# A change to a kernel

A Trainium2 kernel in Tile. Each change is traced through the code before it is run; then its result is given, and at the end why.

## The inputs

From the reference program:

~~~python
D_MODEL = 1024
BATCH = 1
SEQ = 1024
DEPTH = 1
MLA_HEADS = 8
QK_NOPE = 64
QK_ROPE = 32
V_HEAD = 64
Q_LORA = 256
KV_LORA = 128
ROPE_THETA = 10000.0
Q_BLOCK = 128
MLA_WIDTH = MLA_HEADS * V_HEAD
RWKV_HEADS = 8
RWKV_HEAD = 64
RWKV_WIDTH = RWKV_HEADS * RWKV_HEAD
DECAY_LORA = 64
A_LORA = 64
GATE_LORA = 128
GN_EPS = 64e-5
N_BRANCHES = 2
MIX_WIDTH = MLA_WIDTH + RWKV_WIDTH
FFN_HIDDEN = 2816
CONV_WIDTH = 3
NORM_EPS = 1e-6
MLA_COLS = Q_LORA + KV_LORA + QK_ROPE
RWKV_COLS = 3 * RWKV_WIDTH + A_LORA + 2 * DECAY_LORA + 2 * GATE_LORA
GATE_COLS = N_BRANCHES * D_MODEL
IN_COLS = MLA_COLS + RWKV_COLS + GATE_COLS
kernel_name = "hybrid_mla_rwkv7_gated_encoder"
~~~

The reference program's inputs, by name, type and shape:

~~~text
x: float32 [1, 1024, 1024]
positions: int32 [1, 1024]
norm_mix_g: float32 [1, 1024]
w_in: float32 [1, 1024, 4448]
b_gate: float32 [1, 2, 1024]
q_a_norm_g: float32 [1, 256]
kv_a_norm_g: float32 [1, 128]
w_uq: float32 [1, 256, 768]
w_ukv: float32 [1, 128, 1024]
qn_norm_g: float32 [1, 64]
qr_norm_g: float32 [1, 32]
kn_norm_g: float32 [1, 64]
kr_norm_g: float32 [1, 32]
shift_mu: float32 [1, 2, 1984]
w0: float32 [1, 2, 512]
w2: float32 [1, 2, 64, 512]
a0: float32 [1, 512]
a2: float32 [1, 64, 512]
g2: float32 [1, 2, 128, 512]
k_k: float32 [1, 512]
k_a: float32 [1, 512]
r_k: float32 [1, 8, 64]
ln_x_g: float32 [1, 512]
ln_x_b: float32 [1, 512]
w_o: float32 [1, 1024, 1024]
w_merge: float32 [1, 1024, 1024]
norm_ffn_g: float32 [1, 1024]
w_ffn_gate: float32 [1, 1024, 2816]
w_ffn_up: float32 [1, 1024, 2816]
ffn_conv_w: float32 [1, 3, 2816]
ffn_conv_b: float32 [1, 2816]
w_ffn_down: float32 [1, 2816, 1024]
~~~

## The kernel

This version passes the check below. Parts that the changes do not touch are left out, as marked.

~~~python
import math
from contextlib import ExitStack
import numpy as np
import concourse.bass as bass
import concourse.tile as tile
from concourse import mybir
from concourse._compat import with_exitstack
F32 = mybir.dt.float32
R = mybir.dt.float32r
I32 = mybir.dt.int32
AF = mybir.ActivationFunctionType
ALU = mybir.AluOpType
AX_X = mybir.AxisListType.X
PSUM = bass.MemoryType.PSUM
DRAM = bass.MemoryType.DRAM
D = 1024
T = 1024
FFN = 2816
NF = FFN // 128
NCH = 16
C = 64
NPAIR = 4
DECAY = math.exp(-0.5)
GN_EPS = 64e-5
EPS = 1e-6
GROUPS = ((0, 6), (6, 12), (12, 17), (17, 22))
C_ID, C_B64, C_ONE, C_CTR, C_B16, C_MF, C_TI = 0, 128, 256, 384, 512, 640, 768
C_FREQ = 1280
C_EPS = 1281
C_GNE = 1282
C_KKB = 1283
NCONST = 1284
KK_SHIFT = 22
SC_BUFS = 2
NG_A = 8
# ... lines 36 to 45 stand in the diff
    ("gmix", 8), ("bgate", 16), ("mp", 16), ("mn", 16), ("gqa", 2), ("gkva", 1), ("gqn", 1), ("gkn", 1),
    ("gq1", 1), ("gq2", 1), ("gkr", 1), ("w0f", 4), ("w0b", 4), ("a0", 4), ("kk", 4), ("ka", 4), ("rk", 4),
    ("lng", 4), ("lnb", 4), ("gffn", 8), ("cw0", NF), ("cw1", NF), ("cw2", NF), ("cb", NF),
)
VOFF = {}
_o = 0
for _n, _w in VSPEC:
    VOFF[_n] = _o
    _o += _w
NVEC = _o
T_CQ, T_CKV, T_L1, T_L2, T_GF, T_GB, T_RKV, T_GATE = 0, 2, 3, 4, 5, 6, 7, 19
NT_IN = 35
@with_exitstack
def block_kernel(ctx: ExitStack, tc: tile.TileContext, a):
    nc = tc.nc
    V, S, G = nc.vector, nc.scalar, nc.gpsimd
    mult, add, sub = ALU.mult, ALU.add, ALU.subtract
    H = (slice(0, 64), slice(64, 128))
    NOSYNC = mybir.DependencyInfo(mybir.DependencyClass.NoSync, mybir.DependencyReason.DATA)
    def pool(name, bufs=1, side="left", space=bass.MemoryType.SB):
        return tc.tile_pool(name=name, bufs=bufs, side=side, space=space, reuse_waits="tile")
    def psum(name, bufs=1, side="left"):
        return tc.tile_pool(name=name, bufs=bufs, side=side, space=PSUM, reuse_waits="tile")
    cp = ctx.enter_context(pool("cp"))
    dr = ctx.enter_context(tc.tile_pool(name="dr", bufs=1, space=DRAM))
    SETS = {AF.Exp: "natural_log_exp_and_others", AF.Ln: "natural_log_exp_and_others", AF.Sigmoid: "sigmoid_and_others",
            AF.Tanh: "sigmoid_and_others", AF.Sin: "trig_and_small", AF.Silu: "silu_and_others"}
    cur = {"set": None, "load": None, "group": []}
    def act(out, in_, func, **kw):
        name = SETS.get(func)
        if name is None:
            return S.activation(out, in_, func, **kw)
        if name != cur["set"]:
            ld = S.preload_act_table_set(name)
            for g in cur["group"]:
                tc.add_manual_dep(ld.ins, g.ins.name, NOSYNC, reason="table set order")
            if cur["load"] is not None and not cur["group"]:
                tc.add_manual_dep(ld.ins, cur["load"].ins.name, NOSYNC, reason="table set order")
            cur.update(set=name, load=ld, group=[])
        i = S.activation(out, in_, func, **kw)
        tc.add_manual_dep(i.ins, cur["load"].ins.name, NOSYNC, reason="table set order")
        cur["group"].append(i)
        return i
# ... lines 89 to 92 left out
    ident = cst[:, C_ID:C_ID + 128]
    b64 = cst[:, C_B64:C_B64 + 128]
    ones = cst[:, C_ONE:C_ONE + 128]
    ctr = cst[:, C_CTR:C_CTR + 128]
# ... lines 97 to 100 left out
    def vc(name, i=0, rows=slice(0, 128)):
        o = VOFF[name] + i
        return vec[rows, o:o + 1]
    def dt(name, shape):
        return dr.tile(shape, F32, name=name)
    d_gate = [dt(f"d_gate{j}", [128, T]) for j in range(16)]
    d_gl = [dt(f"d_gl{d}", [128, T]) for d in range(2)]
    d_rw = {q: [dt(f"d_{q}{p}", [128, T]) for p in range(NPAIR)]
            for q in ("r", "k", "v", "kk", "nb", "s0", "s1", "bo")}
    d_qh = [dt(f"d_qh{h}", [96, T]) for h in range(8)]
    d_ql = [dt(f"d_ql{h}", [96, T]) for h in range(8)]
# ... lines 112 to 119 left out
    def halves(n=T):
        return [slice(i, i + 512) for i in range(0, n, 512)]
    def split(x, hi, lo, eng=None):
        S.copy(hi, x)
        (eng or G).tensor_tensor(out=lo, in0=x, in1=hi.bitcast(F32), op=sub)
    wpool = {}
    def wload(src, n, tag="w"):
        wp = wpool[0]
        raw = wp.tile([128, n], F32, tag="wraw", name=f"{tag}raw")
        nc.sync.dma_start(raw, src)
        hi = wp.tile([128, n], R, tag="whi", name=f"{tag}hi")
        lo = wp.tile([128, n], R, tag="wlo", name=f"{tag}lo")
        split(raw, hi, lo)
        return hi, lo
    def mm3(ps, wh, wl, xs, first=True, last=True):
        n = len(xs)
        for k, (xh, xl) in enumerate(xs):
            ws = slice(k * 128, (k + 1) * 128)
            for hs in halves():
                nc.tensor.matmul(ps[:, hs], wh[:, ws], xh[:, hs], start=(first and k == 0), stop=False)
                nc.tensor.matmul(ps[:, hs], wh[:, ws], xl[:, hs], start=False, stop=False)
            for hs in halves():
                nc.tensor.matmul(ps[:, hs], wl[:, ws], xh[:, hs], start=False, stop=(last and k == n - 1))
    def mm32(ps, w, x, first=True, last=True):
        for hs in halves():
            nc.tensor.matmul(ps[:, hs], w, x[:, hs], start=first, stop=last)
    def rsqrt_(out, ss, scale, bias):
        act(out, ss, AF.Ln, scale=scale, bias=bias)
        act(out, out, AF.Exp, scale=-0.5)
    scb_ = ExitStack()
    cbp = scb_.enter_context(pool("cbp"))
    smask = cbp.tile([128, 512], F32, name="smask")
    G.memset(smask, 1.0)
    G.memset(smask.rearrange("p (c t) -> p c t", t=C)[:, :, 0:1], 0.0)
    TTt = [cbp.tile([128, NCH, C], F32, name=f"TT{d}") for d in range(2)]
    for d in range(2):
        G.memset(TTt[d], 0.0)
    saR = ExitStack()
    psA = saR.enter_context(psum("psA", 2, "right"))
    hp = saR.enter_context(pool("hp", side="right"))
    hh = hp.tile([128, 8, T], R, name="hh")
    hl = hp.tile([128, 8, T], R, name="hl")
    wpool[0] = saR.enter_context(pool("wpa", 2, side="right"))
# ... lines 163 to 165 left out
    psm = saL.enter_context(psum("psm", 2))
    def mid():
        return psm.tile([128, T], F32, tag="m2", name="m2")
    with pool("xp") as xp:
        xt = xp.tile([128, 8, T], F32, name="xt")
        ss = mid()
        for k in range(8):
            nc.sync.dma_start(xt[:, k, :], a["xT"][k * 128:(k + 1) * 128, :])
            sq = xp.tile([128, T], F32, tag="xsq", name="xsq", bufs=2)
            S.activation(sq, xt[:, k, :], AF.Square)
# ... lines 176 to 183 left out
    ap_ = saL.enter_context(pool("ap"))
    tp = saL.enter_context(pool("tp", 3))
    c0 = ap_.tile([128, 16], F32, name="c0")
    om, on = VOFF["mp"], VOFF["mn"]
    V.tensor_tensor(out=c0, in0=vec[:, om:om + 16], in1=vec[:, on:on + 16], op=add)
    V.tensor_scalar(c0, c0, -1.0, 1.0, op0=mult, op1=add)
    ka1 = ap_.tile([128, 4], F32, name="ka1")
    oka = VOFF["ka"]
    V.tensor_scalar(ka1, vec[:, oka:oka + 4], -1.0, 1.0, op0=mult, op1=add)
    gqs = ap_.tile([128, 3], F32, name="gqs")
    for i, n in enumerate(("gqn", "gq1", "gq2")):
        V.tensor_scalar(gqs[:, i:i + 1], vc(n), 1.0 / math.sqrt(96.0), None, op0=mult)
    def tt(n, bufs=None, tag="tp"):
# ... lines 197 to 199 left out
        ps = big()
        mm3(ps, wh, wl, hx)
        return ps
    def shift(ps, i, out):
        S.activation(out, ps, AF.Identity, scale=c0[:, i:i + 1])
        V.scalar_tensor_tensor(out=out[:, 1:], in0=ps[:, :-1], scalar=vc("mp", i), in1=out[:, 1:], op0=mult, op1=add)
        V.scalar_tensor_tensor(out=out[:, :-1], in0=ps[:, 1:], scalar=vc("mn", i), in1=out[:, :-1], op0=mult, op1=add)
    def normed(tiles, wts, gains, n, outs):
        ssq = mid()
        for i, t in enumerate(tiles):
            sq = tt("sq")
            S.activation(sq, t, AF.Square)
# ... lines 212 to 218 left out
    def rotary_tables():
        posi = tp.tile([128, T], I32, tag="tp", name="posi")
        nc.sync.dma_start(posi, a["pos"].to_broadcast([128, T]))
# ... lines 222 to 225 left out
        for dst, off, fin in ((sinT, 0.0, 0.0), (cosT, 0.25, 0.5 * math.pi)):
            kq = tt("kq")
            V.tensor_scalar(kq, ang, 1.0 / (2 * math.pi), off, op0=mult, op1=add)
            V.tensor_scalar(kq, kq, magic, -magic, op0=add, op1=add)
            src = ang
            rest = 2 * math.pi
            for bits in (8, 8, 8, 24):
                if bits == 24:
                    cc = float(np.float32(rest))
                else:
                    m, e = math.frexp(rest)
                    cc = math.ldexp(math.floor(m * 2 ** bits), e - bits)
                rest -= cc
                V.scalar_tensor_tensor(out=dst, in0=kq, scalar=-cc, in1=src, op0=mult, op1=add)
                src = dst
            pi_ = 3.1415925
            if fin:
                V.tensor_scalar(dst, dst, fin, pi_, op0=add, op1=ALU.min)
                V.tensor_scalar(dst, dst, -pi_, None, op0=ALU.max)
            else:
                V.tensor_scalar(dst, dst, pi_, -pi_, op0=ALU.min, op1=ALU.max)
# ... lines 247 to 250 left out
        ps = inproj(T_CQ + i)
# ... lines 252 to 254 left out
    ps = inproj(T_CKV)
    ckv = tt("ckv", bufs=3, tag="cq")
    S.copy(ckv, ps)
# ... lines 258 to 264 left out
    cqh = ap_.tile([128, 2, T], R, name="cqh")
    cql = ap_.tile([128, 2, T], R, name="cql")
# ... lines 267 to 269 left out
    ckh = ap_.tile([128, T], R, name="ckh")
    ckl = ap_.tile([128, T], R, name="ckl")
    split(ckv, ckh, ckl, V)
    def key_rope():
        kro = slice(64, 128)
        sq = tt("sqk")
        S.activation(sq[kro, :], l2[kro, :], AF.Square)
        ssq = mid()
        for hs in halves():
# ... lines 279 to 282 left out
        V.scalar_tensor_tensor(out=kr[kro, :], in0=l2[kro, :], scalar=vc("gkr", 0, kro), in1=rs[kro, :], op0=mult, op1=mult)
        A_, B_ = slice(64, 96), slice(96, 128)
        ka, kb = tt("ka", 2, "hi"), tt("kb", 2, "lo")
        V.tensor_tensor(out=ka[A_, :], in0=kr[A_, :], in1=cosT[A_, :], op=mult)
        V.tensor_tensor(out=kb[A_, :], in0=kr[B_, :], in1=sinT[B_, :], op=mult)
        V.tensor_tensor(out=ka[A_, :], in0=ka[A_, :], in1=kb[A_, :], op=sub)
        V.tensor_tensor(out=ka[B_, :], in0=kr[B_, :], in1=cosT[B_, :], op=mult)
        V.tensor_tensor(out=kb[B_, :], in0=kr[A_, :], in1=sinT[A_, :], op=mult)
        V.tensor_tensor(out=ka[B_, :], in0=ka[B_, :], in1=kb[B_, :], op=add)
        krh = tp.tile([128, T], R, tag="tp", name="krh")
        krl = tp.tile([128, T], R, tag="tp", name="krl")
        split(ka[kro, :], krh[kro, :], krl[kro, :], V)
        for dst, src in ((d_krh, krh), (d_krl, krl)):
            nc.sync.dma_start(dst[0:16, :], src[64:80, :].bitcast(F32))
            nc.sync.dma_start(dst[16:32, :], src[96:112, :].bitcast(F32))
# ... lines 298 to 302 left out
    def hilo(x):
        hi = tp.tile([128, T], R, tag="hi", name="hi", bufs=2)
        lo = tp.tile([128, T], R, tag="lo", name="lo", bufs=2)
# ... lines 306 to 310 left out
        ps = mid()
# ... lines 312 to 315 left out
        ps = mid()
        mm3(ps, wh, wl, [(ckh, ckl)])
        return ps
    def mla_nope(j):
        for up, g, dh, dl in ((up_q, gqs[:, 0:1], d_qh, d_ql), (up_k, vc("gkn"), d_kh, d_kl)):
# ... lines 321 to 324 left out
            for dst, src in ((dh, hi), (dl, lo)):
                for i in range(2):
                    nc.sync.dma_start(dst[2 * j + i][0:64, :], src[64 * i:64 * i + 64, :].bitcast(F32))
    def mla_rope():
        qs = []
        for i in range(2):
            ps = up_q(4 + i)
            q = tt("q1", 3, "cq")
            S.copy(q, ps)
            qs.append(q)
        normed(qs, b16, [gqs[:, 1:2], gqs[:, 2:3]], 32.0, qs)
        q1, q2 = qs
        for half, (x, y, op) in enumerate(((q1, q2, sub), (q2, q1, add))):
            o, t = tt("o"), tt("t")
            V.tensor_tensor(out=o, in0=x, in1=cosT, op=mult)
            G.tensor_tensor(out=t, in0=y, in1=sinT, op=mult)
            V.tensor_tensor(out=o, in0=o, in1=t, op=op)
            hi, lo = hilo(o)
            for dst, src in ((d_qh, hi), (d_ql, lo)):
                for h in range(8):
                    nc.sync.dma_start(dst[h][64 + 16 * half:80 + 16 * half, :], src[16 * h:16 * h + 16, :].bitcast(F32))
    def mla_v():
        wh, wl = wload(a["w_uv"], 512)
        for kt in range(0, 8, 2):
            ps = mid()
            for j in range(2):
                ks = slice((kt + j) * 128, (kt + j + 1) * 128)
                o = ps[:, j * 512:(j + 1) * 512]
                nc.tensor.matmul(o, ckh[:, ks], wh, start=True, stop=False)
                nc.tensor.matmul(o, ckl[:, ks], wh, start=False, stop=False)
                nc.tensor.matmul(o, ckh[:, ks], wl, start=False, stop=True)
            hi = tp.tile([128, T], R, tag="hi", name="vhi", bufs=2)
            lo = tp.tile([128, T], R, tag="lo", name="vlo", bufs=2)
            S.copy(hi, ps)
            V.tensor_tensor(out=lo, in0=ps, in1=hi.bitcast(F32), op=sub)
            for dst, src in ((d_vh, hi), (d_vl, lo)):
                for j in range(2):
                    nc.sync.dma_start(dst[:, :, kt + j, :].rearrange("a p c -> p a c"),
                                      src[:, j * 512:(j + 1) * 512].bitcast(F32).rearrange("p (a c) -> p a c", a=4))
    def rw_in(p):
        rt, kt, vt = tt("rt", 1, "rt"), tt("kt", 1, "kt"), tt("vt", 1, "vt")
        shift(inproj(T_RKV + 3 * p), 4 + p, rt)
        nc.sync.dma_start(d_rw["r"][p], rt)
        shift(inproj(T_RKV + 3 * p + 1), 8 + p, kt)
        shift(inproj(T_RKV + 3 * p + 2), 12 + p, vt)
        nc.sync.dma_start(d_rw["v"][p], vt)
        return rt, kt, vt
    def rw_prep(p, rt, kt, vt):
        cs = slice(p * 128, (p + 1) * 128)
        at = tt("at", 1, "at")
        for dst, wt, src, bias, key in (
            (at, a2w[0:64, cs], l1[0:64, :], vc("a0", p), None),
            (None, a2w[64:128, cs], l1[64:128, :], vc("w0f", p), "s0"),
            (None, w2b[:, cs], l2[0:64, :], vc("w0b", p), "s1"),
        ):
            ps = mid()
            mm32(ps, wt, src)
            if dst is None:
                dst = tt("sg")
            act(dst, ps, AF.Sigmoid, bias=bias)
            if key:
                nc.sync.dma_start(d_rw[key][p], dst)
        sq = tt("sq")
        S.activation(sq, kt, AF.Square, scale=vc("kk", p))
# ... lines 389 to 392 left out
        act(nr, nr, AF.Ln, scale=float(2.0 ** KK_SHIFT))
        act(nr, nr, AF.Exp, scale=-0.5, bias=kkb)
        kk = tt("kk")
        V.scalar_tensor_tensor(out=kk, in0=kt, scalar=vc("kk", p), in1=nr, op0=mult, op1=mult)
        nc.sync.dma_start(d_rw["kk"][p], kk)
        nb = tt("nb")
        V.scalar_tensor_tensor(out=nb, in0=at, scalar=-1.0, in1=kk, op0=mult, op1=mult)
        nc.sync.dma_start(d_rw["nb"][p], nb)
        kf = tt("kf")
        S.activation(kf, at, AF.Identity, scale=vc("ka", p), bias=ka1[:, p:p + 1])
        G.tensor_tensor(out=kf, in0=kf, in1=kt, op=mult)
        nc.sync.dma_start(d_rw["k"][p], kf)
        rk = tt("rk")
        V.scalar_tensor_tensor(out=rk, in0=rt, scalar=vc("rk", p), in1=kf, op0=mult, op1=mult)
# ... lines 407 to 409 left out
        V.tensor_tensor(out=bo, in0=bs, in1=vt, op=mult)
        nc.sync.dma_start(d_rw["bo"][p], bo)
    def gates_gen(j, gp):
        wh, wl = wload(a["w_in"][T_GATE + j], 1024)
        ps = big()
        for k in range(8):
            mm3(ps, wh[:, k * 128:(k + 1) * 128], wl[:, k * 128:(k + 1) * 128], hx[k:k + 1], k == 0, k == 7)
            if k < 7:
                yield 1280
        for hs in halves():
            gt = gp.tile([128, 512], F32, tag="gt", name="gt", bufs=1)
            S.activation(gt, ps[:, hs], AF.Identity, bias=vc("bgate", j))
            nc.sync.dma_start(d_gate[j][:, hs], gt)
        yield 1280
    def gates(j0, j1, gp):
        for j in range(j0, j1):
            for _ in gates_gen(j, gp):
                pass
    for p in range(NPAIR):
# ... lines 429 to 435 left out
        gates(p * NG_A // 4, (p + 1) * NG_A // 4, tp)
    for d in range(2):
        gl = tt("gl")
        shift(inproj(T_GF + d), 2 + d, gl)
        act(gl, gl, AF.Sigmoid)
        nc.sync.dma_start(d_gl[d], gl)
    saL.close()
    sb = ExitStack()
    pw = sb.enter_context(psum("pw"))
    wk = sb.enter_context(pool("wk"))
    def v3(t):
        return t.rearrange("p (c t) -> p c t", t=C)
    def scb():
        return pw.tile([128, 512], F32, tag="sc", name="sc", bufs=SC_BUFS)
    def ctb():
        return pw.tile([128, 2, C], F32, tag="ct", name="ct", bufs=CT_BUFS)
    HT = (slice(0, 512), slice(512, 1024))
    DS = (slice(0, 8), slice(8, 16))
# ... lines 454 to 538 stand in the diff
            nt, nj = 31 - s, s // 2 + 1
            tm = wk.tile([128, 32, 16], F32, tag="tm", name="tm")
            V.tensor_tensor(out=tm[:, 0:nt, 0:nj], in0=IN[:, s, s + 1:32][:, :, None].to_broadcast([128, nt, nj]),
                            in1=Ti[:, s, 0:nj][:, None, :].to_broadcast([128, nt, nj]), op=mult)
            V.tensor_tensor(out=Ti[:, s + 1:32, 0:nj], in0=Ti[:, s + 1:32, 0:nj], in1=tm[:, 0:nt, 0:nj], op=add)
        Tq = wk.tile([128, 16, 32], F32, tag="tm", name="Tq")
        S.copy(Tq, Ti.rearrange("p t j -> p j t"))
        dT = dr.tile([2, 2, 16, 2 * NCH, 32], F32, tag="dT", name="dT", bufs=2)
        dU = dr.tile([2, 32, 2 * NCH, 16], F32, tag="dU", name="dU", bufs=2)
        for h in range(2):
            for b in range(2):
                i0 = (h * 2 + b) * 32
# ... lines 551 to 569 stand in the diff
            for b in range(2):
                r0 = h * 64 + b * 32
# ... lines 572 to 578 stand in the diff
        for c in range(NCH):
            for h in range(2):
                ia, ib = slice(h * 64, h * 64 + 32), slice(h * 64 + 32, h * 64 + 64)
                nc.tensor.matmul(p3[ib, c], NM[ia, c, 32:64], U[ia, :, c, :], start=True, stop=True)
        for h in range(2):
            ib = slice(h * 64 + 32, h * 64 + 64)
            for i in range(2):
                (S.copy if i else V.tensor_copy)(Y[ib].rearrange("p c (j q) -> p c j q", q=2)[:, :, :, i], p3[ib, :, i, :])
        yield "y", 1300
        ps = scb()
        p3 = ps.rearrange("p (c t) -> p c t", t=32)
        for c in range(NCH):
            for h in range(2):
                ia, ib = slice(h * 64, h * 64 + 32), slice(h * 64 + 32, h * 64 + 64)
                nc.tensor.matmul(p3[ia, c], Y[ib, c, :], TT[ib, c, 32:64], start=True, stop=True)
# ... lines 594 to 605 stand in the diff
        def chunk_out(i, Sp, sa):
            ct = ctb()
            for d, hs in each():
# ... lines 609 to 615 stand in the diff
        for i in range(8):
            fin = w == 1 and i == 7
            first = Sc is None
            ct = ctb()
            for d, hs in each():
                nc.tensor.matmul(ct[hs, d, :], AK[hs, 8 * d + i, 0:64], V2[hs, 8 * d + i, :], start=(d == 0),
# ... lines 622 to 628 stand in the diff
                chunk_out(*o_late)
            if not first and not fin:
                sm = wk.tile([128, 2, C], F32, tag="sm", name="sm", bufs=2)
                V.tensor_tensor(out=sm, in0=Sc, in1=pcv[:, :, i:i + 1].to_broadcast([128, 2, C]), op=mult)
            yield 0
            ct = ctb()
            for d, hs in each():
                nc.tensor.matmul(ct[hs, d, :], TT[hs, 8 * d + i, :], rh[hs, d, :], start=(d == 0), stop=(d == 1))
            sa = wk.tile([128, 2, C], F32, tag="sa", name="sa", bufs=3)
            V.tensor_copy(sa, ct)
            yield 0
            Sp = Sc
            if not fin:
                ct = ctb()
                for d, hs in each():
                    nc.tensor.matmul(ct[hs, d, :], BT[hs, 8 * d + i, 64:128], V2[hs, 8 * d + i, :], start=(d == 0), stop=False)
                for d, hs in each():
                    nc.tensor.matmul(ct[hs, d, :], BT[hs, 8 * d + i, 0:64], sa[hs, d, :], start=False, stop=(d == 1))
                Sc = wk.tile([128, 2, C], F32, tag="Sc", name="Sc", bufs=3)
                if first:
                    V.tensor_copy(Sc, ct)
                else:
                    V.tensor_tensor(out=Sc, in0=ct, in1=sm, op=add)
            o_late = (i, Sp, sa)
            yield 0
        state["S"] = Sc
        chunk_out(*o_late)
    def gnorm(p, w, osb):
        if w == 0:
            state["ob"] = wk.tile([128, T], F32, tag="ob", name="ob")
        ob = state["ob"]
        for d in range(2):
            hs = HT[w ^ d]
            g2 = wk.tile([128, 128], F32, tag="g2", name="g2")
            nc.sync.dma_start(g2, a["g2"][:, d, p * 128:(p + 1) * 128])
            bo = wk.tile([128, 512], F32, tag="gbo", name="gbo")
            nc.sync.dma_start(bo, d_rw["bo"][p][:, hs])
            gl = wk.tile([128, 512], F32, tag="ggl", name="ggl")
            nc.sync.dma_start(gl, d_gl[d][:, hs])
            sq = wk.tile([128, 512], F32, tag="gy", name="gsq", bufs=2)
            S.activation(sq, osb[:, d, :], AF.Square)
            yield 0
            ps = scb()
            nc.tensor.matmul(ps, b64, sq, start=True, stop=True)
            rs = wk.tile([128, 512], F32, tag="grs", name="grs")
            rsqrt_(rs, ps, 1.0 / 64, gneps)
            V.scalar_tensor_tensor(out=rs, in0=osb[:, d, :], scalar=vc("lng", p), in1=rs, op0=mult, op1=mult)
            y = wk.tile([128, 512], F32, tag="gy", name="gy", bufs=2)
            V.scalar_tensor_tensor(out=y, in0=rs if d == 0 else rs[:, ::-1], scalar=vc("lnb", p), in1=bo, op0=add, op1=add)
            yield 853
            ps = scb()
            nc.tensor.matmul(ps, g2, gl, start=True, stop=True)
            if w == 0:
                V.tensor_tensor(out=ob[:, hs], in0=ps, in1=y, op=mult)
            else:
                V.tensor_tensor(out=y, in0=ps, in1=y, op=mult)
                G.tensor_tensor(out=ob[:, hs], in0=ob[:, hs], in1=y, op=add)
            yield 853
        if w == 1:
            nc.sync.dma_start(d_ob[p], ob)
    wk0 = sb.enter_context(pool("wk0"))
# ... lines 690 to 736 stand in the diff
        V.tensor_scalar(vh[:, 4 * i:4 * i + 4, 64:128], z, 0.0, 1.0, op0=mult, op1=add)
        V.tensor_scalar(vl[:, 4 * i:4 * i + 4, 64:128], z, 0.0, None, op0=mult)
    def maxima(h):
        qh, kh = qk[h % 2]
        mx2 = at.tile([128, 8, 2], F32, tag="mx2", name="mx2", bufs=2)
        for qt in range(8):
            for i2, hs in enumerate(halves()):
                ps = pv.tile([128, 512], F32, tag="st", name="mxp", bufs=3)
                nc.tensor.matmul(ps, qh[0:96, qt * 128:(qt + 1) * 128], kh[0:96, hs], start=True, stop=True)
                V.tensor_reduce(out=mx2[:, qt, i2:i2 + 1], in_=ps, axis=AX_X, op=ALU.max)
                yield 213
        mx = at.tile([128, 8], F32, tag="mx", name="mx", bufs=2)
        V.tensor_tensor(out=mx, in0=mx2[:, :, 0], in1=mx2[:, :, 1], op=ALU.max)
        yield 0
        pm = pv.tile([128, 512], F32, tag="st", name="pm", bufs=3)
        nc.tensor.transpose(pm[0:8, 0:128], mx, ident)
        mr = at.tile([8, 128], R, tag="mr", name="mr", bufs=2)
        S.activation(mr, pm[0:8, 0:128], AF.Copy, scale=-1.0)
        dm = dr.tile([8, 128], F32, tag="dm", name="dm", bufs=2)
        nc.sync.dma_start(dm, mr.bitcast(F32))
        nc.sync.dma_start(qh[96:97, :].bitcast(F32), dm.rearrange("a b -> (a b)")[None, :])
        yield 213
    def load_h(h):
        qh, kh = qk[h % 2]
        nc.sync.dma_start(qh[0:96, :].bitcast(F32), d_qh[h])
# ... lines 762 to 768 stand in the diff
        for dst, src in ((vh, d_vh), (vl, d_vl)):
            for i in range(2):
                nc.sync.dma_start(dst[:, ks, 128 * i:128 * i + 64].bitcast(F32), src[p, :, ks, 64 * i:64 * i + 64])
    def attention():
        load_h(0)
        yield 0
        yield from maxima(0)
        for part in range(2):
            load_l(0, part)
            load_v(0, part)
        late = []
        po = {}
        oa = {}
        def values(h, q2, kt, ph, pl):
            p, i = h // 2, h % 2
            own, oth = H[i], H[1 - i]
            vs = slice(64 * i, 64 * i + 128)
            qs = HT[q2]
            if kt == 0:
                po[0] = pv.tile([128, 512], F32, tag="pv", name="po")
                if i == 0 and q2 == 0:
                    oa[0] = at.tile([128, T], F32, tag="oa", name="oa")
            nc.tensor.matmul(po[0], vh[:, kt, vs], ph, start=(kt == 0), stop=False)
            nc.tensor.matmul(po[0], vh[:, kt, vs], pl, start=False, stop=False)
            nc.tensor.matmul(po[0], vl[:, kt, vs], ph, start=False, stop=(kt == 7))
            if kt == 7:
                rc = at.tile([128, 512], F32, tag="rc", name="rc")
                act(rc[own, :], po[0][oth, :], AF.Ln)
                act(rc[own, :], rc[own, :], AF.Exp, scale=-1.0)
                V.tensor_tensor(out=oa[0][own, qs], in0=po[0][own, :], in1=rc[own, :], op=mult)
                if i == 1 and q2 == 1:
                    nc.sync.dma_start(d_oa[p], oa[0])
            if i == 1 and q2 == 1 and kt % 4 == 3 and p < NPAIR - 1:
                load_v(p + 1, kt // 4)
        for h in range(8):
            qh, kh = qk[h % 2]
            nxt = maxima(h + 1) if h < 7 else iter(())
            done = 0
            for q2 in range(2):
                qs = HT[q2]
# ... lines 809 to 817 stand in the diff
                    pl = at.tile([128, 512], R, tag="pl", name="pl", bufs=PH_BUFS)
                    split(pe, ph, pl)
                    if q2 == 1 and kt % 4 == 3 and h < 7:
                        load_l(h + 1, kt // 4)
                    cost = 640
                    late.append((h, q2, kt, ph, pl))
                    step = q2 * 8 + kt
                    if step == 0 and h < 7:
                        load_h(h + 1)
                    while done < min(18, 18 * (step - 3) // 9):
                        cost += next(nxt, 0)
                        done += 1
                    yield cost
                    if len(late) > LAG:
                        values(*late.pop(0))
                        yield 640
        while late:
            values(*late.pop(0))
# ... lines 836 to 875 stand in the diff
        gn = gnorm(p, w, osb)
        next(gn)
    for _ in att:
        next(gn, None)
    for _ in gn:
        pass
    sb.close()
    scb_.close()
    psc = ctx.enter_context(psum("psc", 4))
    wpool[0] = ctx.enter_context(pool("wpc", 2))
    def big4():
        return psc.tile([128, T], F32, tag="b4", name="b4")
    xp2 = ctx.enter_context(pool("xp2"))
    x2 = xp2.tile([128, 8, T], F32, name="x2")
    for j in range(8):
        nc.sync.dma_start(x2[:, j, :], a["xT"][j * 128:(j + 1) * 128, :])
    with ExitStack() as sc2:
        op = sc2.enter_context(pool("op", side="right"))
        oh = op.tile([128, 8, T], R, name="oh")
        ol = op.tile([128, 8, T], R, name="ol")
        yp = sc2.enter_context(pool("yp", side="right"))
        yh = yp.tile([128, 8, T], R, name="yh")
        yl = yp.tile([128, 8, T], R, name="yl")
        for i in range(8):
            t = yp.tile([128, T], F32, tag="gt0", name="ld")
            nc.sync.dma_start(t, (d_oa + d_ob)[i])
            split(t, oh[:, i, :], ol[:, i, :], V)
        for j in range(8):
# ... lines 904 to 913 left out
            V.tensor_tensor(out=acc[0], in0=acc[0], in1=acc[1], op=add)
            split(acc[0], yh[:, j, :], yl[:, j, :], V)
        for j in range(8):
# ... lines 917 to 919 left out
            V.tensor_tensor(out=x2[:, j, :], in0=ps, in1=x2[:, j, :], op=add)
    h2p = ctx.enter_context(pool("h2p", side="right"))
    h2h = h2p.tile([128, 8, T], R, name="h2h")
    h2l = h2p.tile([128, 8, T], R, name="h2l")
    fp = ctx.enter_context(pool("fp", side="right"))
    ss = big4()
    for k in range(8):
        sq = fp.tile([128, T], F32, tag="f0", name="sq2", bufs=2)
        S.activation(sq, x2[:, k, :], AF.Square)
# ... lines 929 to 933 left out
        V.scalar_tensor_tensor(out=xn, in0=x2[:, k, :], scalar=vc("gffn", k), in1=rs, op0=mult, op1=mult)
        split(xn, h2h[:, k, :], h2l[:, k, :], V)
    h2x = [(h2h[:, k, :], h2l[:, k, :]) for k in range(8)]
    sh = fp.tile([128, 6, T], R, name="sh")
    sl = fp.tile([128, 6, T], R, name="sl")
    for gi, (f0, f1) in enumerate(GROUPS):
        for f in range(f0, f1):
# ... lines 941 to 947 left out
            S.activation(cv, pg, AF.Identity, scale=vc("cw1", f), bias=vc("cb", f))
            V.scalar_tensor_tensor(out=cv[:, 1:], in0=pg[:, :-1], scalar=vc("cw0", f), in1=cv[:, 1:], op0=mult, op1=add)
            V.scalar_tensor_tensor(out=cv[:, :-1], in0=pg[:, 1:], scalar=vc("cw2", f), in1=cv[:, :-1], op0=mult, op1=add)
            sg = fp.tile([128, T], F32, tag="f1", name="sg2", bufs=2)
            act(sg, cv, AF.Silu)
            V.tensor_tensor(out=sg, in0=pu, in1=sg, op=mult)
            split(sg, sh[:, f - f0, :], sl[:, f - f0, :], V)
        n = f1 - f0
        for j in range(8):
# ... lines 957 to 959 left out
            V.tensor_tensor(out=x2[:, j, :], in0=ps, in1=x2[:, j, :], op=add)
            if gi == len(GROUPS) - 1:
                nc.sync.dma_start(a["outT"][j * 128:(j + 1) * 128, :], x2[:, j, :])
def _consts():
# ... lines 964 to 978 left out
    inv = np.float32(10000.0) ** (-np.arange(0, 32, 2, dtype=np.float32) / np.float32(32))
    c[:, C_FREQ] = inv.astype(np.float32)[p % 16]
# ... lines 981 to 989 left out
def _layout(x):
# ... lines 991 to 1013 left out
    vals = {
# ... lines 1015 to 1019 left out
        "w0f": _cols(g["w0"][0, 0]), "w0b": _cols(g["w0"][0, 1]), "a0": _cols(g["a0"][0]), "kk": _cols(g["k_k"][0]),
# ... lines 1021 to 1024 left out
    vecs = np.concatenate([vals[n] for n, _ in VSPEC], 1)
    return {
        "xT": g["x"][0].T, "pos": g["positions"].astype(np.int32), "consts": _consts(), "vecs": vecs,
# ... lines 1028 to 1045 left out
~~~

## The check

Each version is built for the chip and then run in the instruction-level simulator with its race detector on. The run must end, and the outputs must be finite and agree with the reference within bounds. A version can fail by a data race, a semaphore race, a deadlock, NaN or inf, wrong values, a read of memory that it has not written, or a refusal by the build. The simulator fills memory that was never written with NaN and refuses most reads of bytes that still belong to an earlier tile. Tile gives a tile its slot at its first write; tiles of one tag take their slots in the order in which the code first writes them, while other ready work may be reordered; a deadlock over slots is found when the kernel is built.

## Change 1, to the kernel above

~~~diff
--- before.py
+++ after.py
@@ -36,10 +36,17 @@
 PE_BUFS = 2
 PH_BUFS = 4
 LAG = 3
-PREP_END = 16
-P0_AT = 19
-Y_AT = (20, 22)
-PREP0 = {**{k: 2 for k in range(8, 22)}, 50: 1, 54: 1}
+PROLOGUE = {
+    0: ((0, 0, "a0", 9), (0, 0, "a1", 9)), 6: ((0, 0, None, 2),), 7: ((0, 0, None, 2),), 8: ((0, 0, "inv", 9), (0, 1, "b0", 9)),
+    10: ((0, 1, "b1", 9),), **{k: ((0, 1, None, 1),) for k in range(14, 34)}, 26: ((0, 1, None, 1), (0, 0, "u", 9)),
+    35: ((0, 0, "y", 9),), 38: ((0, 0, "t", 9),), 36: ((1, 0, "a0", 9),), 39: ((1, 0, "a1", 9),),
+    **{k: ((1, 0, None, 1),) for k in range(46, 50)}, 50: ((1, 0, "inv", 9),), 60: ((1, 1, "b0", 9),),
+}
+SLOT = {
+    0: ((1, 1, "b1", 9),), **{k: ((1, 1, None, 2),) for k in range(2, 12)}, 12: ((2, 0, "a0", 9), (1, 0, "u", 9)),
+    13: ((2, 0, "a1", 9),), 15: ((1, 0, "y", 9),), 17: ((1, 0, "t", 9),),
+    18: ((2, 0, None, 2),), 19: ((2, 0, None, 2),), 20: ((2, 0, "inv", 9),), 22: ((2, 1, "b0", 9),),
+}
 QUOTA = (0.09, 0.205, 0.32, 0.435, 0.55, 0.665, 0.78, 1.0)
 CT_BUFS = 2
 VSPEC = (
@@ -454,85 +461,56 @@
     mk = cst[:, C_MF:C_MF + 128]
     mo = mk[:, None, :].to_broadcast([128, 4, 128])
     state = {}
-    def prep(p, w, n, q):
-        def ld(src):
-            t = wk.tile([128, T], F32, tag="ld", name="ld", bufs=3)
-            nc.sync.dma_start(t, src)
-            return t
-        def dirs(t):
-            return v3(t[:, HT[w]]), v3(t[:, HT[1 - w]][:, ::-1])
-        sg = wk.tile([128, T], F32, tag="ld", name="sg", bufs=3)
-        for d in range(2):
-            hs = HT[w ^ d]
-            nc.sync.dma_start(sg[:, hs], d_rw[f"s{d}"][p][:, hs])
-        for d in range(2):
-            t = sg[:, HT[w]] if d == 0 else sg[:, HT[1 - w]][:, ::-1]
-            V.tensor_tensor_scan(t, smask, t, 0.0, mult, add)
+    def half(src):
+        t = wk.tile([128, 512], F32, tag="ld", name="ld", bufs=4)
+        nc.sync.dma_start(t, src)
+        return t
+    def dirs(d, t):
+        return v3(t if d == 0 else t[:, ::-1])
+    def prep_a(p, w, n, q):
+        hts = (HT[w], HT[1 - w])
         Pp = wk.tile([128, NCH, C + 1], F32, tag="Pp", name="Pp")
         iP = wk.tile([128, NCH, C], F32, tag="iP", name="iP")
         pin, pex, last = Pp[:, :, 1:65], Pp[:, :, 0:64], Pp[:, :, 64:65]
         G.memset(Pp[:, :, 0:1], 1.0)
-        for d, t in enumerate(dirs(sg)):
-            act(pin[:, DS[d]], t, AF.Exp, scale=-DECAY)
-            act(iP[:, DS[d]], t, AF.Exp, scale=DECAY)
-        pcs = wk.tile([128, NCH], F32, tag="pcs", name="pcs", bufs=2)
+        for d in range(2):
+            sg = half(d_rw[f"s{d}"][p][:, hts[d]])
+            t = sg if d == 0 else sg[:, ::-1]
+            V.tensor_tensor_scan(t, smask, t, 0.0, mult, add)
+            act(pin[:, DS[d]], dirs(d, sg), AF.Exp, scale=-DECAY)
+            act(iP[:, DS[d]], dirs(d, sg), AF.Exp, scale=DECAY)
+        pcs = wk.tile([128, NCH], F32, tag="pcs", name="pcs", bufs=3)
         V.tensor_copy(pcs[:, :, None], last)
-        pre = {"kk": ld(d_rw["kk"][p]), "nb": ld(d_rw["nb"][p])}
-        yield "p0", 0
-        own = wk1_[0] if n % 2 else wk0
-        AX = own.tile([128, NCH, 128], F32, tag="AX", name="AX")
+        q.update(pin=pin, pcs=pcs)
+        yield "a0", 0
         BK = wk.tile([128, NCH, 128], F32, tag="BK", name="BK")
-        for key, eng, dst, f in (("kk", V, AX[:, :, 0:64], pex), ("nb", G, BK[:, :, 0:64], iP),
-                                 ("r", V, AX[:, :, 64:128], pin), ("k", G, BK[:, :, 64:128], iP)):
-            src = pre[key] if key in pre else ld(d_rw[key][p])
-            for d, t in enumerate(dirs(src)):
-                eng.tensor_tensor(out=dst[:, DS[d]], in0=t, in1=f[:, DS[d]], op=mult)
-        vt = ld(d_rw["v"][p])
-        vr = wk.tile([128, 512], F32, tag="tm", name="vr")
-        S.copy(vr, vt[:, HT[1 - w]][:, ::-1])
-        yield "p1", 0
-        V2 = own.tile([128, NCH, C], F32, tag="V2", name="V2")
-        for d, src in enumerate((vt[:, HT[w]], vr)):
+        AXk = wk.tile([128, NCH, C], F32, tag="AXk", name="AXk", bufs=3)
+        for key, eng, dst, f in (("nb", G, BK[:, :, 0:64], iP), ("kk", V, AXk, pex), ("k", G, BK[:, :, 64:128], iP)):
+            for d in range(2):
+                eng.tensor_tensor(out=dst[:, DS[d]], in0=dirs(d, half(d_rw[key][p][:, hts[d]])), in1=f[:, DS[d]], op=mult)
+        q.update(BK=BK, AXk=AXk)
+        yield "a1", 0
+        NM = wk.tile([128, NCH, C], F32, tag="NM", name="NM")
+        for c0_ in (0, 8):
             ps = scb()
             p3 = ps.rearrange("p (c t) -> p c t", t=C)
             for c in range(8):
                 for hs in H:
-                    nc.tensor.matmul(p3[hs, c, :], src[:, c * 64:(c + 1) * 64], ctr[:, hs], start=True, stop=True)
+                    nc.tensor.matmul(p3[hs, c, :], BK[hs, c0_ + c, 0:64], AXk[hs, c0_ + c, :], start=True, stop=True)
                 if c == 3:
-                    yield "v2", 650
-            S.copy(V2[:, DS[d], :], p3)
-            yield "v2", 650
-        NM = wk.tile([128, NCH, C], F32, tag="NM", name="NM")
-        QB = own.tile([128, NCH, C], F32, tag="QB", name="QB")
-        AK = own.tile([128, NCH, 128], F32, tag="AK", name="AK")
-        for j in range(2):
-            for c0_ in range(0, NCH, 4):
-                ps = scb()
-                p3 = ps.rearrange("p (c t) -> p c t", t=128)
-                for c in range(4):
-                    for hs in H:
-                        nc.tensor.matmul(p3[hs, c, :], BK[hs, c0_ + c, 64 * j:64 * j + 64], AX[hs, c0_ + c, :],
-                                         start=True, stop=True)
-                    if c == 1:
-                        yield "sc", 650
-                cc = slice(c0_, c0_ + 4)
-                if j == 0:
-                    V.tensor_tensor(out=NM[:, cc, :], in0=p3[:, :, 0:64], in1=mo[:, :, 0:64], op=mult)
-                    V.tensor_tensor(out=QB[:, cc, :], in0=p3[:, :, 64:128], in1=mo[:, :, 64:128], op=mult)
-                else:
-                    V.tensor_tensor(out=AK[:, cc, :], in0=p3, in1=mo, op=mult)
-                if j == 0 and c0_ == 12:
-                    dn = dr.tile([2, 2, NCH, 32, 32], F32, tag="dn", name="dn", bufs=2)
-                    for h in range(2):
-                        for b in range(2):
-                            r0 = h * 64 + b * 32
-                            nc.sync.dma_start(dn[h, b].rearrange("c s t -> s c t"), NM[r0:r0 + 32, :, b * 32:b * 32 + 32])
-                    IN = wk.tile([128, 32, 32], F32, tag="iP", name="IN")
-                    for i in range(4):
-                        nc.sync.dma_start(IN[32 * i:32 * i + 32], dn[i // 2, i % 2][None].to_broadcast([2, NCH, 32, 32]))
-                yield "sc", 650
-            bk = BK[:, :, 64 * j:64 * j + 64]
-            G.tensor_tensor(out=bk, in0=bk, in1=pcs[:, :, None].to_broadcast([128, NCH, C]), op=mult)
+                    yield "nm", 650
+            V.tensor_tensor(out=NM[:, c0_:c0_ + 8, :], in0=p3, in1=mk[:, None, 0:64].to_broadcast([128, 8, C]), op=mult)
+            if c0_ == 0:
+                yield "nm", 650
+        dn = dr.tile([2, 2, NCH, 32, 32], F32, tag="dn", name="dn", bufs=2)
+        for h in range(2):
+            for b in range(2):
+                r0 = h * 64 + b * 32
+                nc.sync.dma_start(dn[h, b].rearrange("c s t -> s c t"), NM[r0:r0 + 32, :, b * 32:b * 32 + 32])
+        IN = wk.tile([128, 32, 32], F32, tag="iP", name="IN")
+        for i in range(4):
+            nc.sync.dma_start(IN[32 * i:32 * i + 32], dn[i // 2, i % 2][None].to_broadcast([2, NCH, 32, 32]))
+        yield "nm", 650
         Ti = wk.tile([128, 32, 16], F32, tag="Ti", name="Ti")
         S.copy(Ti, cst[:, C_TI:C_TI + 512].rearrange("p (t j) -> p t j", j=16))
         for s in range(31):
@@ -551,19 +529,7 @@
                 nc.sync.dma_start(dT[h, b].rearrange("j q t -> q j t"), Tq[i0:i0 + 32])
                 if b == 0:
                     nc.sync.dma_start(dU[h].rearrange("t q j -> q t j"), Ti[i0:i0 + 32])
-        BT = own.tile([128, NCH, 128], F32, tag="BT", name="BT")
-        for j in range(2):
-            for c0_ in range(0, NCH, 8):
-                ps = scb()
-                p3 = ps.rearrange("p (c t) -> p c t", t=C)
-                for c in range(8):
-                    for hs in H:
-                        nc.tensor.matmul(p3[hs, c, :], BK[hs, c0_ + c, 64 * j:64 * j + 64], ident[hs, hs],
-                                         start=True, stop=True)
-                    if c == 3:
-                        yield "bt", 650
-                S.copy(BT[:, c0_:c0_ + 8, 64 * j:64 * j + 64], p3)
-                yield "bt", 650
+        yield "inv", 0
         TT = TTt[n % 2]
         U = wk.tile([128, 2, NCH, 16], F32, tag="Ti", name="U")
         for h in range(2):
@@ -572,7 +538,7 @@
                 nc.sync.dma_start(TT[r0:r0 + 32, :, b * 32:b * 32 + 32],
                                   dT[h, b].rearrange("j (q c) t -> (j q) c t", q=2))
             nc.sync.dma_start(U[h * 64:h * 64 + 32].rearrange("p q c j -> p (q c) j"), dU[h])
-        yield "inv", 0
+        yield "u", 0
         Y = wk.tile([128, NCH, 32], F32, tag="tm", name="Y")
         ps = scb()
         p3 = ps.rearrange("p (c q j) -> p c q j", q=2, j=16)
@@ -594,12 +560,80 @@
         for h in range(2):
             ia = slice(h * 64, h * 64 + 32)
             (S.copy if h else V.tensor_copy)(TT[ia, :, 32:64], p3[ia])
-        q.update(AX=AX, QB=QB, AK=AK, BT=BT, V2=V2, TT=TT, pcs=pcs)
+        q.update(TT=TT)
         yield "t", 1300
+    def prep_b(p, w, n, q):
+        hts = (HT[w], HT[1 - w])
+        rr = [half(d_rw["r"][p][:, hts[d]]) for d in range(2)]
+        yield "b0", 0
+        own = wk1_[0] if n % 2 else wk0
+        AXk, BK = q["AXk"], q["BK"]
+        AXr = own.tile([128, NCH, C], F32, tag="AXr", name="AXr")
+        for d in range(2):
+            V.tensor_tensor(out=AXr[:, DS[d]], in0=dirs(d, rr[d]), in1=q["pin"][:, DS[d]], op=mult)
+        vs = [half(d_rw["v"][p][:, hts[d]]) for d in range(2)]
+        vr = wk.tile([128, 512], F32, tag="ld", name="vr", bufs=4)
+        S.copy(vr, vs[1][:, ::-1])
+        yield "b1", 0
+        V2 = own.tile([128, NCH, C], F32, tag="V2", name="V2")
+        for d, src in enumerate((vs[0], vr)):
+            ps = scb()
+            p3 = ps.rearrange("p (c t) -> p c t", t=C)
+            for c in range(8):
+                for hs in H:
+                    nc.tensor.matmul(p3[hs, c, :], src[:, c * 64:(c + 1) * 64], ctr[:, hs], start=True, stop=True)
+                if c == 3:
+                    yield "v2", 650
+            S.copy(V2[:, DS[d], :], p3)
+            yield "v2", 650
+        QB = own.tile([128, NCH, C], F32, tag="QB", name="QB")
+        for c0_ in (0, 8):
+            ps = scb()
+            p3 = ps.rearrange("p (c t) -> p c t", t=C)
+            for c in range(8):
+                for hs in H:
+                    nc.tensor.matmul(p3[hs, c, :], BK[hs, c0_ + c, 0:64], AXr[hs, c0_ + c, :], start=True, stop=True)
+                if c == 3:
+                    yield "qb", 650
+            V.tensor_tensor(out=QB[:, c0_:c0_ + 8, :], in0=p3, in1=mk[:, None, 64:128].to_broadcast([128, 8, C]), op=mult)
+            yield "qb", 650
+        AK = own.tile([128, NCH, 128], F32, tag="AK", name="AK")
+        for j in range(2):
+            if j == 0:
+                bk = BK[:, :, 0:64]
+                G.tensor_tensor(out=bk, in0=bk, in1=q["pcs"][:, :, None].to_broadcast([128, NCH, C]), op=mult)
+            for c0_ in (0, 8):
+                ps = scb()
+                p3 = ps.rearrange("p (c t) -> p c t", t=C)
+                for c in range(8):
+                    for hs in H:
+                        nc.tensor.matmul(p3[hs, c, :], BK[hs, c0_ + c, 64:128], (AXk, AXr)[j][hs, c0_ + c, :],
+                                         start=True, stop=True)
+                    if c == 3:
+                        yield "ak", 650
+                V.tensor_tensor(out=AK[:, c0_:c0_ + 8, 64 * j:64 * j + 64], in0=p3,
+                                in1=mk[:, None, 64 * j:64 * j + 64].to_broadcast([128, 8, C]), op=mult)
+                yield "ak", 650
+        bk = BK[:, :, 64:128]
+        G.tensor_tensor(out=bk, in0=bk, in1=q["pcs"][:, :, None].to_broadcast([128, NCH, C]), op=mult)
+        BT = own.tile([128, NCH, 128], F32, tag="BT", name="BT")
+        q.update(AXr=AXr, QB=QB, AK=AK, BT=BT, V2=V2)
+        for j in range(2):
+            for c0_ in (0, 8):
+                ps = scb()
+                p3 = ps.rearrange("p (c t) -> p c t", t=C)
+                for c in range(8):
+                    for hs in H:
+                        nc.tensor.matmul(p3[hs, c, :], BK[hs, c0_ + c, 64 * j:64 * j + 64], ident[hs, hs],
+                                         start=True, stop=True)
+                    if c == 3:
+                        yield "bt", 650
+                S.copy(BT[:, c0_:c0_ + 8, 64 * j:64 * j + 64], p3)
+                yield "bt", 650
     def each():
         return [(d, hs) for d in range(2) for hs in H]
     def chain(w, q, osb):
-        AX, QB, AK, BT, V2, TT, pcs = (q[n] for n in ("AX", "QB", "AK", "BT", "V2", "TT", "pcs"))
+        AXk, AXr, QB, AK, BT, V2, TT, pcs = (q[n] for n in ("AXk", "AXr", "QB", "AK", "BT", "V2", "TT", "pcs"))
         pcv = pcs.rearrange("p (d c) -> p d c", d=2)
         Sc = state["S"] if w else None
         o_late = None
@@ -609,7 +643,7 @@
                 nc.tensor.matmul(ct[hs, d, :], V2[hs, 8 * d + i, :], AK[hs, 8 * d + i, 64:128], start=(d == 0), stop=False)
             if Sp is not None:
                 for d, hs in each():
-                    nc.tensor.matmul(ct[hs, d, :], Sp[hs, d, :], AX[hs, 8 * d + i, 64:128], start=False, stop=False)
+                    nc.tensor.matmul(ct[hs, d, :], Sp[hs, d, :], AXr[hs, 8 * d + i, :], start=False, stop=False)
             for d, hs in each():
                 nc.tensor.matmul(ct[hs, d, :], sa[hs, d, :], QB[hs, 8 * d + i, :], start=False, stop=(d == 1))
             S.copy(osb[:, :, i * 64:(i + 1) * 64], ct)
@@ -622,7 +656,7 @@
                                  stop=(first and d == 1))
             if not first:
                 for d, hs in each():
-                    nc.tensor.matmul(ct[hs, d, :], AX[hs, 8 * d + i, 0:64], Sc[hs, d, :], start=False, stop=(d == 1))
+                    nc.tensor.matmul(ct[hs, d, :], AXk[hs, 8 * d + i, :], Sc[hs, d, :], start=False, stop=(d == 1))
             rh = wk.tile([128, 2, C], F32, tag="rh", name="rh", bufs=2)
             S.copy(rh, ct)
             if o_late is not None:
@@ -690,47 +724,43 @@
     wk1_ = []
     units = [(p, w) for p in range(NPAIR) for w in range(2)]
     qs_ = [{} for _ in units]
-    preps = [prep(p, w, n, qs_[n]) for n, (p, w) in enumerate(units)]
-    def advance(g, until=None, count=1):
+    preps = [(prep_a(p, w, n, qs_[n]), prep_b(p, w, n, qs_[n])) for n, (p, w) in enumerate(units)]
+    def advance(n, part, until=None, count=1):
         cost = 0
-        while count > 0:
-            x = next(g, None)
+        while n < 8 and count > 0:
+            x = next(preps[n][part], None)
             if x is None:
-                return None
+                break
             if x[1]:
                 count -= 1
             cost += x[1]
             if x[0] == until:
                 break
         return cost
-    man = sb.enter_context(tc.manual_schedule(engines={mybir.EngineType.PE}))
+    tc_man = sb.enter_context(tc.manual_schedule(engines={mybir.EngineType.PE}))
     with pool("gp", 1, side="right") as gp:
         def rest_of_gates():
             for j in range(NG_A, 16):
                 yield from gates_gen(j, gp)
-        g = rest_of_gates()
-        n = (16 - NG_A) * 8
-        pos = PREP0
-        for k in range(n):
-            next(g)
-            if k in pos:
-                for _ in range(pos[k]):
-                    advance(preps[0])
-        next(g, None)
-        while advance(preps[0]) is not None:
-            pass
-        advance(preps[1], "p0")
+        for k, _ in enumerate(rest_of_gates()):
+            for n, part, until, count in PROLOGUE.get(k, ()):
+                advance(n, part, until, count)
     saR.close()
     pv = sb.enter_context(psum("pv", 1, "right"))
     wk1_.append(sb.enter_context(pool("wk1", side="right")))
     at = sb.enter_context(pool("at", side="right"))
     vh, vl = (at.tile([128, 8, 192], R, name=f"v{x}") for x in "hl")
     qk = [(at.tile([128, T], R, name=f"qh{i}"), at.tile([128, T], R, name=f"kh{i}")) for i in range(2)]
-    ql, kl = at.tile([96, T], R, name="ql"), at.tile([96, T], R, name="kl")
+    ql, kl = at.tile([128, T], R, name="ql"), at.tile([128, T], R, name="kl")
     for qh, kh in qk:
         nc.sync.dma_start(kh[64:96, :].bitcast(F32), d_krh)
         for hs in halves():
-            V.tensor_scalar(kh[96:97, hs], smask[0:1, :], 0.0, 1.0, op0=mult, op1=add)
+            for t in (qh, kh):
+                V.tensor_scalar(t[96:128, hs], smask[96:128, :], 0.0, None, op0=mult)
+            V.tensor_scalar(kh[96:97, hs], smask[96:97, :], 0.0, 1.0, op0=mult, op1=add)
+    for hs in halves():
+        for t in (ql, kl):
+            V.tensor_scalar(t[96:128, hs], smask[96:128, :], 0.0, None, op0=mult)
     nc.sync.dma_start(kl[64:96, :].bitcast(F32), d_krl)
     for i in range(2):
         z = smask[:, 0:256].rearrange("p (c t) -> p c t", t=64)
@@ -762,7 +792,7 @@
         nc.sync.dma_start(kh[0:64, :].bitcast(F32), d_kh[h])
     def load_l(h, part):
         hs = HT[part]
-        nc.sync.dma_start(ql[:, hs].bitcast(F32), d_ql[h][:, hs])
+        nc.sync.dma_start(ql[0:96, hs].bitcast(F32), d_ql[h][:, hs])
         nc.sync.dma_start(kl[0:64, hs].bitcast(F32), d_kl[h][:, hs])
     def load_v(p, part):
         ks = slice(4 * part, 4 * part + 4)
@@ -809,9 +839,9 @@
                 for kt in range(8):
                     ks = slice(kt * 128, (kt + 1) * 128)
                     ps = pv.tile([128, 512], F32, tag="st", name="st", bufs=3)
-                    nc.tensor.matmul(ps, kh[0:97, ks], qh[0:97, qs], start=True, stop=False)
-                    nc.tensor.matmul(ps, kh[0:96, ks], ql[:, qs], start=False, stop=False)
-                    nc.tensor.matmul(ps, kl[:, ks], qh[0:96, qs], start=False, stop=True)
+                    nc.tensor.matmul(ps, kh[:, ks], qh[:, qs], start=True, stop=False)
+                    nc.tensor.matmul(ps, kh[:, ks], ql[:, qs], start=False, stop=False)
+                    nc.tensor.matmul(ps, kl[:, ks], qh[:, qs], start=False, stop=True)
                     pe = at.tile([128, 512], F32, tag="pe", name="pe", bufs=PE_BUFS)
                     act(pe, ps, AF.Exp)
                     ph = at.tile([128, 512], R, tag="ph", name="ph", bufs=PH_BUFS)
@@ -836,40 +866,24 @@
             yield 640
     att = attention()
     ATT = 16 * 213 + 213 + 8 * 16 * 1280 + 7 * 17 * 213
-    PREP = 28 * 650 + 2600
     gn = None
     sent = 0.0
     for u, (p, w) in enumerate(units):
         osb = wk.tile([128, 2, 512], F32, tag="osb", name="osb", bufs=2)
-        pq = preps[u + 1] if u < 7 else iter(())
         quota = ATT * QUOTA[u]
-        base, spent, mine = sent, 0.0, 0.0
-        extra = (4 * 853 if gn else 0) + (PREP if u < 7 else 0)
-        total = quota - base + extra
+        spent = 0.0
+        total = quota - sent + (4 * 853 if gn else 0) + (20 * 650 + 2600 if u < 7 else 0) + (4 * 650 if u < 6 else 0)
         for k, _ in enumerate(chain(w, qs_[u], osb)):
-            if k == 0:
-                advance(pq, "p1")
-            elif k <= 2:
-                spent += advance(pq) or 0
-            elif k < PREP_END:
-                for _ in range(2):
-                    spent += advance(pq, "inv") or 0
-            elif k in Y_AT:
-                spent += advance(pq) or 0
-            if k == P0_AT and u < 6:
-                advance(preps[u + 2], "p0")
+            for dn_, part, until, count in SLOT.get(k, ()):
+                spent += advance(u + dn_, part, until, count)
             if gn and k >= 1:
-                x = next(gn, None)
-                spent += x or 0
+                spent += next(gn, None) or 0
             while spent < total * (k + 1) / 24 and sent < quota:
                 x = next(att, None)
                 if x is None:
                     break
                 sent += x
                 spent += x
-        if u < 7:
-            while advance(pq) is not None:
-                pass
         if gn:
             for _ in gn:
                 pass
~~~

### Trace

1. Hunks in order.
 - Constants: `PREP0`, `PREP_END`, `P0_AT` and `Y_AT` give way to the tables `PROLOGUE` and `SLOT`, whose entries are (unit, part, until, count).
 - `prep` becomes `prep_a`: half-width `ld` tiles (4 slots), `AXk` in `wk` (3 slots), `pcs` with 3 slots, and `NM` scored alone through `scb()`.
 - The `BT` block leaves `prep`, and yields "inv" and "u" are placed anew.
 - `prep_b` is new: `AXr`, `V2`, `QB`, `AK` and `BT` in `own`, plus both scalings of `BK`.
 - `chain` reads `AXk` and `AXr`.
 - The driver has a new `advance(n, part, until, count)`. Its calls come only from the two tables, and both drains are gone.
 - Attention: `ql`/`kl` grow to 128 rows, rows 96:128 are zeroed, and the matmuls use all rows.
 - Budget: `20 * 650 + 2600`, plus `4 * 650`.

2. Prologue trips. `gates_gen` yields 7 times at `if k < 7` and once at the end, so 8 gates give k = 0..63. All keys up to 60 are therefore met. At k=0 `prep_a(0)` runs to "a0", then "a1". The "nm" yields are c==3, `c0_ == 0`, c==3 and the final one: 4. Keys 6 and 7 take 2 each, which matches. At k=8 it reaches "inv". For unit 1, keys 46..49 take four, which also matches.

3. Slots of `ld`. At k=8 "b0" fills two with `rr`. At k=10 both are read for `AXr`, then two `vs` take the other slots and `vr` takes a fifth turn, reusing `rr[0]`. Its reader is already issued and needs no later PE work. `vs[0]` and `vr` are read by the v2 matmuls at k=14..17, and the next `half` is at k=36. In the steady state "b0" at slot 22 is followed by "b1" at slot 0 with no `half` between. No cycle over `ld` slots.

4. Single-slot tiles. `Pp(0)` has its last read in the "b1" stage at k=10, and `Pp(1)` is first written at k=36. `iP` is read up to "a1", then `IN` takes the slot and ends by "inv", before k=36. `BK(0)` is read by `prep_b(0)`, and `BK(1)` is written at k=39. Is `prep_b(0)` finished by then? That needs its yields counted.

5. Yields with nonzero cost in `prep_b`.
 - v2: for each of 2 `d`, one at `c == 3` and one after `S.copy(V2...)`: 4.
 - qb: two `c0_`, two each: 4.
 - ak: 2 `j` × 2 `c0_` × 2: 8.
 - bt: 2 × 2 × 2: 8.

 Total: 24. `advance` subtracts one per nonzero yield (`if x[1]: count -= 1`).

6. Calls that reach `prep_b(0)`: "b0" at k=8, "b1" at k=10, then `**{k: ((0, 1, None, 1),) for k in range(14, 34)}`. That is 20 keys. The later entry `26: ((0, 1, None, 1), (0, 0, "u", 9))` replaces key 26 and still holds one, so the sum stays 20. Keys 35, 36, 38 and 39 name part 0.

 The 20 trips by hand: k=14..17 v2, 18..21 qb, 22..29 ak, and 30..33 the first four bt yields. The 20th yield stands after `S.copy(BT[:, c0_:c0_ + 8, 64 * j:64 * j + 64], p3)` with j=0, c0_=8. The generator stops there. The j=1 half, `BT[:, :, 64:128]`, has not been issued.

7. Does any later call finish it? In the unit loop `advance(u + dn_, ...)` has part 1 only for `dn_` = 1 (slots 0 and 2..11) and `dn_` = 2 (slot 22). The smallest unit reached is 1, so `prep_b(0)` is never resumed. The old `while advance(preps[0]) is not None: pass` and the drain after each chain are deleted, and none replaces them. The steady state has the same gap: `range(2, 12)` at 2 each is again 20 of 24. The budget `20 * 650` repeats that number. The old constant 28 agrees with the old body (v2 4, sc 16, bt 8); the new bodies also sum to 28, as nm 4 plus 24, not 4 plus 20.

8. Does the missing half get read? `q.update(AXr=AXr, QB=QB, AK=AK, BT=BT, V2=V2)` stands before the bt loop, so `chain(0, qs_[0], osb)` finds every name and Python raises nothing. For i=0 `fin` is false, since w=0. The chain issues `nc.tensor.matmul(ct[hs, d, :], BT[hs, 8 * d + i, 64:128], V2[hs, 8 * d + i, :], start=(d == 0), stop=False)`. With d=0, i=0 it reads chunk 0, columns 64:128, of unit 0's `BT`. The only writer of those columns is the unissued j=1 copy. `BT` is a fresh tile in `wk0`, first written at j=0 in columns 0:64. Nothing else writes it under that name. The bytes are either untouched or left over from the pools closed by `saL.close()`. This is met in unit 0, before any `gnorm`.

9. Could a slot deadlock in the build come first? `AXk` and `pcs` have three slots: chain u reads unit u, `prep_b(u+1)` the next, and `prep_a(u+2)` writes the third at slots 12 and 13. That is three exactly. `NM(u+1)` is read at "y" (slot 15) and `NM(u+2)` is written from slot 18. `TTt[n % 2]` for u+1 is filled at slot 12, after chain u-1 has ended. `BK(u+2)` at slot 13 waits only on issued readers of `BK(u+1)`. No cycle found.

10. Space. The `wk` change is `ld` 12288 to 8192, `AXk` +12288 and `pcs` +64; `wk0` and `wk1` each lose 4096. The attention phase grows by 64 bytes.
 - `wk` sums to 73472: ld 8192, Pp 4160, iP 4096, pcs 192, BK 8192, AXk 12288, NM 4096, Ti and tm 4096, osb 8192, rh and sm 2048, sa and Sc 3072, ob 4096, g2 512, gbo and ggl 4096, gy and grs 6144.
 - In the gate phase the right side holds hp 65536, wpa 24576 and gp 2048. With wk 73472, wk0 28672, cbp 10240 and about 5904 for `cst` and `vec`, that is 210448, against about 212992.
 - The attention phase with the same base is about 211.6 thousand, so the gate phase is not the new peak. Lines that could add to `cp` are left out, but they count equally in both. The 64 bytes leave only a small doubt.

11. Attention rows. `V.tensor_scalar(t[96:128, hs], smask[96:128, :], 0.0, None, op0=mult)` zeroes `qh`, `kh`, `ql` and `kl` from finite 1s and 0s. Then `kh` row 96 becomes 1, and `maxima` later writes `qh` row 96 by DMA. `ql` row 96 is zero and `kl` row 96 is zero, so the two correction products gain nothing. The 128-row operands are fully written: `kh`/`kl` 64:96 come from `d_krh`/`d_krl`, 0:64 from `load_h`/`load_l`, and `qh`/`ql` 0:96 from the same loaders. The operands start on partition 96 and sit in one quadrant. Closed.

12. Weighing. The one certain fault is the short count: 20 advances against 24 yields with both drains removed, which leaves columns 64:128 of every `BT` unwritten. The first chain step reads them on any schedule. A build refusal over 64 bytes is remote, and NaN or wrong values would only follow the same read. The forecast is a read of memory that this tile never wrote.

Verdict before the run: it reads memory that it has not written, or goes out of bounds (chance of passing: 3 in 100).

### Result

The version read memory that it had not written, or went out of bounds.

~~~text
RuntimeError: Attempt to read data for sbuf tensor BT_3223 (id: 384) accessed memory that's potentially conflicting with
  - kt_2080 (line 204, id: 253)
  - vt_2081 (line 204, id: 254)
~~~

## Trying a fix

Steps 6 to 8 found this. `BT_3223` matches unit 0's `BT`, whose columns 64:128 no issued copy wrote. The message places bytes of `kt_2080` and `vt_2081` there, tiles from before `saL.close()`. Both tables and the budget need 24 trips, ending before the next `BK` is written.

~~~diff
--- before.py
+++ after.py
@@ -39,10 +39,10 @@
 PROLOGUE = {
     0: ((0, 0, "a0", 9), (0, 0, "a1", 9)), 6: ((0, 0, None, 2),), 7: ((0, 0, None, 2),), 8: ((0, 0, "inv", 9), (0, 1, "b0", 9)),
-    10: ((0, 1, "b1", 9),), **{k: ((0, 1, None, 1),) for k in range(14, 34)}, 26: ((0, 1, None, 1), (0, 0, "u", 9)),
+    10: ((0, 1, "b1", 9),), **{k: ((0, 1, None, 2 if k >= 30 else 1),) for k in range(14, 34)}, 26: ((0, 1, None, 1), (0, 0, "u", 9)),
     35: ((0, 0, "y", 9),), 38: ((0, 0, "t", 9),), 36: ((1, 0, "a0", 9),), 39: ((1, 0, "a1", 9),),
     **{k: ((1, 0, None, 1),) for k in range(46, 50)}, 50: ((1, 0, "inv", 9),), 60: ((1, 1, "b0", 9),),
 }
 SLOT = {
-    0: ((1, 1, "b1", 9),), **{k: ((1, 1, None, 2),) for k in range(2, 12)}, 12: ((2, 0, "a0", 9), (1, 0, "u", 9)),
+    0: ((1, 1, "b1", 9),), **{k: ((1, 1, None, 2),) for k in range(1, 12)}, 12: ((1, 1, None, 2), (2, 0, "a0", 9), (1, 0, "u", 9)),
     13: ((2, 0, "a1", 9),), 15: ((1, 0, "y", 9),), 17: ((1, 0, "t", 9),),
     18: ((2, 0, None, 2),), 19: ((2, 0, None, 2),), 20: ((2, 0, "inv", 9),), 22: ((2, 1, "b0", 9),),
@@ -873,5 +873,5 @@
         quota = ATT * QUOTA[u]
         spent = 0.0
-        total = quota - sent + (4 * 853 if gn else 0) + (20 * 650 + 2600 if u < 7 else 0) + (4 * 650 if u < 6 else 0)
+        total = quota - sent + (4 * 853 if gn else 0) + (24 * 650 + 2600 if u < 7 else 0) + (4 * 650 if u < 6 else 0)
         for k, _ in enumerate(chain(w, qs_[u], osb)):
             for dn_, part, until, count in SLOT.get(k, ()):
~~~

The prologue now gives 16 + 8 = 24 trips, ending at k=33 before `BK(1)` at k=39. The unit loop gives 22 + 2 = 24, ending in slot 12 before `BK(u+2)` in slot 13. Even counts leave no half-filled `scb()` tile when `gnorm` takes its turn. No tile grows. The remaining risk is a second fault in the attention rows that the early stop hid, or one in the patch's new slot order; none was found in the printed lines. Chance of passing: 87 in 100.

The patched version passed the check.

The run confirms that 24 trips in both tables let every `BT` be completed, and it passed attention too; it was not run on a chip. The patch cures the fault and keeps the whole split into `prep_a` and `prep_b`. It gives up only spacing: two trips at k=30..33, and two more at slots 1 and 12. No hunk was run alone; `24 * 650` only paces attention and closes no missing write.

## Why change 1 failed

The rule comes from the check: most reads of bytes that still belong to an earlier tile are refused, the matmul's read of `BT` here among them, so every column that `chain` reads needs its writer issued first. Before the change, `while advance(preps[0]) is not None` and the drain after each chain ran each generator to its end, whatever the counts were.

A chip would be harmed: by the code, the state update would multiply leftover bytes into `Sc` (not run).

The trace in hindsight. Steps 5 to 8 decided it, and they hold. The recounts agree: 73472 bytes for `wk`, 210448 in the gate phase, and 211664 in the attention phase with the printed tiles. Step 10 left a small doubt because some `cp` lines are left out; the first result already settled it, since the program was built and ran as far as this read. That also bears out step 9, which found no slot cycle. Step 8 left open whether the bytes were untouched or left over; the message shows them left over. The failing run did not test step 11 on the attention rows; the patched version ran through them and passed. No second fault showed.

To carry over. When drains of a generator are replaced by a fixed table of advances, count its costed yields against the advances granted, in the prologue and in the steady state. Check also whether its tiles are published before their last write.
